# A change to a kernel

A Trainium2 kernel in Tile. Each change is traced through the code before it is run; then its result is given, and at the end why.

## The reference

~~~python
import jax, jax.numpy as jnp
from jax import lax
import numpy as np
D_MODEL = 2048
BATCH = 1
SEQ = 512
DEPTH = 2
PLE_DIM = 256
EPS = 1e-6
MIX = D_MODEL
CHUNK = 128
A_HEAD = 128
A_WIDTH = MIX // 4
A_HEADS = A_WIDTH // A_HEAD
B_GROUP = 128
B_WIDTH = MIX // 4
B_GROUPS = B_WIDTH // B_GROUP
CONV_W = 3
C_WIDTH = MIX - A_WIDTH - B_WIDTH
C_V = 128
C_HEADS = C_WIDTH // C_V
C_NOPE = 128
C_ROPE = 64
KV_RANK = 512
ROPE_BASE = 10000.0
Q_BLOCK = 128
IN_SPLITS = (A_WIDTH, A_WIDTH, A_WIDTH,
             B_WIDTH, B_WIDTH, B_WIDTH, B_WIDTH,
             C_HEADS * (C_NOPE + C_ROPE), KV_RANK, C_ROPE, C_WIDTH)
IN_WIDTH = 3 * A_WIDTH + 4 * B_WIDTH + C_HEADS * (C_NOPE + C_ROPE) + KV_RANK + C_ROPE + C_WIDTH
kernel_name = 'hybrid_sgu_shortconv_mla_encoder'
def rms_norm(x, g):
    x32 = x.astype(jnp.float32)
    y = x32 * lax.rsqrt(jnp.mean(x32 * x32, axis=-1, keepdims=True) + EPS)
    return y.astype(x.dtype) * g
def rope_tables(positions):
    inv = 1.0 / (ROPE_BASE ** (jnp.arange(0, C_ROPE, 2, dtype=jnp.float32) / C_ROPE))
    ang = positions.astype(jnp.float32)[..., None] * inv
    return jnp.cos(ang), jnp.sin(ang)
def apply_rope(x, cos, sin):
    half = x.shape[-1] // 2
    x1, x2 = x[..., :half], x[..., half:]
    out = jnp.concatenate([x1 * cos - x2 * sin, x2 * cos + x1 * sin], axis=-1)
    return out.astype(x.dtype)
def spatial_gating(u, v, z, v_gain, w_s, b_s):
    bsz, s_len, _ = u.shape
    v = rms_norm(v.reshape(bsz, s_len, A_HEADS, A_HEAD), v_gain)
    vc = v.reshape(bsz, s_len // CHUNK, CHUNK, A_HEADS, A_HEAD)
    s = jnp.einsum('hnm,bkmhc->bknhc', w_s, vc) + b_s.T[None, None, :, :, None]
    return u * s.reshape(bsz, s_len, A_WIDTH) * jax.nn.silu(z)
def short_conv(gate_b, gate_c, h, z, conv_w, conv_b):
    s_len = h.shape[1]
    pad = CONV_W // 2
    xp = jnp.pad(gate_c * h, ((0, 0), (pad, pad), (0, 0)))
    y = conv_b + sum(xp[:, j:j + s_len] * conv_w[j] for j in range(CONV_W))
    return gate_b * y * jax.nn.silu(z)
def latent_attention(q, c_kv, k_rope, z, cos, sin, kv_gain, w_ukv, qn_g, qr_g, kn_g, kr_g):
    bsz, s_len, _ = q.shape
    q = q.reshape(bsz, s_len, C_HEADS, C_NOPE + C_ROPE)
    q_nope = rms_norm(q[..., :C_NOPE], qn_g)
    q_rope = apply_rope(rms_norm(q[..., C_NOPE:], qr_g), cos[:, :, None], sin[:, :, None])
    kv = (rms_norm(c_kv, kv_gain) @ w_ukv).reshape(bsz, s_len, C_HEADS, C_NOPE + C_V)
    k_nope = rms_norm(kv[..., :C_NOPE], kn_g)
    v = kv[..., C_NOPE:]
    k_r = apply_rope(rms_norm(k_rope, kr_g), cos, sin)
    scale = (C_NOPE + C_ROPE) ** -0.5
    n_blk = s_len // Q_BLOCK
    def to_blocks(t):
        return jnp.moveaxis(t.reshape(bsz, n_blk, Q_BLOCK, *t.shape[2:]), 1, 0)
    def attend(blk):
        qn, qr = blk
        s = jnp.einsum('bqhd,bkhd->bhqk', qn, k_nope) + jnp.einsum('bqhr,bkr->bhqk', qr, k_r)
        w = jax.nn.softmax(s.astype(jnp.float32) * scale, axis=-1).astype(v.dtype)
        return jnp.einsum('bhqk,bkhd->bqhd', w, v)
    o = lax.map(attend, (to_blocks(q_nope), to_blocks(q_rope)))
    o = jnp.moveaxis(o, 0, 1).reshape(bsz, s_len, C_WIDTH)
    return o * jax.nn.silu(z)
def setup_inputs(seed: int = 0) -> dict:
    key = jax.random.key(seed)
    ks = jax.random.split(key, 24)
    f32 = jnp.float32
    def nrm(k, shape, scale):
        return jax.random.normal(k, shape, f32) * scale
    def gain(k, shape):
        return 1.0 + 0.01 * jax.random.normal(k, shape, f32)
    return {
        'x': jax.random.normal(ks[0], (BATCH, SEQ, D_MODEL), f32),
        'p': jax.random.normal(ks[1], (DEPTH, BATCH, SEQ, PLE_DIM), f32),
        'positions': jnp.broadcast_to(jnp.arange(SEQ, dtype=jnp.int32), (BATCH, SEQ)),
        'attn_norm': gain(ks[2], (DEPTH, D_MODEL)),
        'w_in': nrm(ks[3], (DEPTH, D_MODEL, IN_WIDTH), D_MODEL ** -0.5),
        'sgu_norm': gain(ks[4], (DEPTH, A_HEADS, A_HEAD)),
        'w_spatial': nrm(ks[5], (DEPTH, A_HEADS, CHUNK, CHUNK), CHUNK ** -0.5),
        'b_spatial': gain(ks[6], (DEPTH, A_HEADS, CHUNK)),
        'conv_w': nrm(ks[7], (DEPTH, CONV_W, B_WIDTH), CONV_W ** -0.5),
        'conv_b': nrm(ks[8], (DEPTH, B_WIDTH), 0.01),
        'kv_norm': gain(ks[9], (DEPTH, KV_RANK)),
        'w_ukv': nrm(ks[10], (DEPTH, KV_RANK, C_HEADS * (C_NOPE + C_V)), KV_RANK ** -0.5),
        'q_nope_norm': gain(ks[11], (DEPTH, C_NOPE)),
        'q_rope_norm': gain(ks[12], (DEPTH, C_ROPE)),
        'k_nope_norm': gain(ks[13], (DEPTH, C_NOPE)),
        'k_rope_norm': gain(ks[14], (DEPTH, C_ROPE)),
        'out_norm': gain(ks[15], (DEPTH, MIX)),
        'w_out': nrm(ks[16], (DEPTH, MIX, D_MODEL), MIX ** -0.5),
        'ple_norm': gain(ks[17], (DEPTH, D_MODEL)),
        'w_ple_gate': nrm(ks[18], (DEPTH, D_MODEL, D_MODEL), D_MODEL ** -0.5),
        'w_ple_proj': nrm(ks[19], (DEPTH, PLE_DIM, D_MODEL), PLE_DIM ** -0.5),
    }
def reference(x, p, positions, attn_norm, w_in, sgu_norm, w_spatial, b_spatial, conv_w, conv_b,
              kv_norm, w_ukv, q_nope_norm, q_rope_norm, k_nope_norm, k_rope_norm,
              out_norm, w_out, ple_norm, w_ple_gate, w_ple_proj):
    cos, sin = rope_tables(positions)
    split_pts = [int(c) for c in np.cumsum(IN_SPLITS)[:-1]]
    out_pts = [A_WIDTH, A_WIDTH + B_WIDTH]
    h = x
    for i in range(DEPTH):
        hn = rms_norm(h, attn_norm[i])
        proj = hn @ w_in[i]
        (a_u, a_v, a_z, b_b, b_c, b_h, b_z, c_q, c_kv, c_kr, c_z) = jnp.split(proj, split_pts, axis=-1)
        y_a = spatial_gating(a_u, a_v, a_z, sgu_norm[i], w_spatial[i], b_spatial[i])
        y_b = short_conv(b_b, b_c, b_h, b_z, conv_w[i], conv_b[i])
        y_c = latent_attention(c_q, c_kv, c_kr, c_z, cos, sin, kv_norm[i], w_ukv[i],
                               q_nope_norm[i], q_rope_norm[i], k_nope_norm[i], k_rope_norm[i])
        g_a, g_b, g_c = jnp.split(out_norm[i], out_pts)
        y = jnp.concatenate([rms_norm(y_a, g_a), rms_norm(y_b, g_b), rms_norm(y_c, g_c)], axis=-1)
        h = h + y @ w_out[i]
        gate = jax.nn.sigmoid(rms_norm(h, ple_norm[i]) @ w_ple_gate[i])
        h = h + gate * (p[i] @ w_ple_proj[i])
    return h
_drawn_inputs = setup_inputs
def setup_inputs(seed=0):
    import zlib
    import numpy as np
    out = dict(_drawn_inputs(seed))
    spreads = {}
    factors = {'attn_norm': 3.048,
     'sgu_norm': 23.067,
     'b_spatial': 23.205,
     'conv_b': 8.0,
     'kv_norm': 5.831,
     'q_nope_norm': 8.0,
     'q_rope_norm': 8.0,
     'k_nope_norm': 8.0,
     'k_rope_norm': 8.0,
     'out_norm': 5.685,
     'ple_norm': 64.0}
    for name, (base, spread) in spreads.items():
        noise = np.random.default_rng([zlib.crc32(name.encode()), seed]).standard_normal(out[name].shape)
        drawn = base * np.exp(spread * noise) if base else spread * noise
        out[name] = __import__('jax').numpy.asarray(drawn.astype(out[name].dtype))
    for name, factor in factors.items():
        out[name] = (out[name] * factor).astype(out[name].dtype)
    return out
~~~

## The kernel

This version passes the check below. Parts that the changes do not touch are left out, as marked.

~~~python
import math
from contextlib import ExitStack
import numpy as np
import concourse.bass as bass
import concourse.tile as tile
from concourse import mybir
from concourse.masks import make_identity
from concourse._compat import with_exitstack
F32 = mybir.dt.float32
F32R = mybir.dt.float32r
I32 = mybir.dt.int32
AF = mybir.ActivationFunctionType
ALU = mybir.AluOpType
AX = mybir.AxisListType
P = 128
S = 512
NT = S // P
D = 2048
KD = D // P
DEPTH = 2
HEADS = 8
NPAIR = HEADS // 2
NOPE, ROPE, VD = 128, 64, 128
HALF = ROPE // 2
RANK = 512
KR = RANK // P
KP = 2
EPS = 1e-6
SCALE = (NOPE + ROPE) ** -0.5
OFF_U, OFF_V, OFF_ZA = 0, 512, 1024
OFF_B, OFF_C, OFF_H, OFF_ZB = 1536, 2048, 2560, 3072
OFF_Q = 3584
OFF_KV = OFF_Q + HEADS * (NOPE + ROPE)
OFF_KR = OFF_KV + RANK
OFF_ZC = OFF_KR + ROPE
G512 = [OFF_ZA, OFF_U, OFF_ZB, OFF_C, OFF_H, OFF_B, OFF_ZC, OFF_ZC + 512]
I_ZA, I_U, I_ZB, I_C, I_H, I_B, I_ZC0, I_ZC1 = range(8)
FQ = 2 * (NOPE + ROPE)
FK = FQ + HALF
C_ATTN, C_PLE, C_OUT, C_KVN, C_QN, C_KN, C_CW, C_CB, C_BS = 0, 16, 32, 48, 52, 53, 54, 66, 70
NCOL = 74
R_SGU, R_QR, R_KR = 0, 512, 576
NROW = 640
INV_FREQ = [
# ... lines 45 to 49 left out
    0.003162277862429619, 0.0023713738191872835, 0.0017782794311642647, 0.0013335214462131262,
    0.0010000000474974513, 0.0007498941849917173, 0.000562341301701963, 0.00042169648804701865,
    0.0003162277862429619, 0.0002371373848291114, 0.00017782794020604342, 0.0001333521504420787,
]
TURNS = {2.0 ** 16: 0.37835047045272496, 2.0 ** 2: 0.6366197723675814}
NU = 60
ST, FN = (2, 2, 2, 1, 1), (1, 1, 0, 1, 0)
def _chunks(value, bits, n):
    out, rest = [], value
    for i in range(1, n + 1):
        step = 2.0 ** (-bits * i)
        c = math.floor(rest / step) * step
        out.append(c)
        rest -= c
    return out, rest
@with_exitstack
def trunk(ctx, tc, xT, pT, pos, freq, pars, rows, wsp, wckv, wv, w512, wq0, wq, wkv, wout, wgate, wple, outT):
    nc = tc.nc
    v, a, g, pe, sync = nc.vector, nc.scalar, nc.gpsimd, nc.tensor, nc.sync
    cst = ctx.enter_context(tc.tile_pool(name="cst", bufs=1))
    lay = ctx.enter_context(tc.tile_pool(name="lay", bufs=1))
    sml = ctx.enter_context(tc.tile_pool(name="sml", bufs=4))
    wst = ctx.enter_context(tc.tile_pool(name="wst", bufs=3))
    tmp = ctx.enter_context(tc.tile_pool(name="tmp", bufs=2))
    big = ctx.enter_context(tc.tile_pool(name="big", bufs=NU))
    psp = ctx.enter_context(tc.tile_pool(name="psp", bufs=8, space=bass.MemoryType.PSUM))
    drp = ctx.enter_context(tc.tile_pool(name="drp", bufs=1, space=bass.MemoryType.DRAM))
    cnt = [0]
    def nm(s):
        cnt[0] += 1
        return f"{s}{cnt[0]}"
    def U(s, dt=F32):
        return big.tile([P, S], dt, tag="u", name=nm(s))
    def T(s, tag, dt=F32):
        return tmp.tile([P, S], dt, tag=tag, name=nm(s), bufs=2)
    BANKS = {"mm": 2, "s": 3, "o": 1, "tr": 2}
    def bank(tag="tr"):
        return psp.tile([P, S], F32, tag=tag, name=nm(tag), bufs=BANKS[tag])
    def small(n, s="sm"):
        return sml.tile([P, n], F32, tag=f"{s}{n}", name=nm(s))
    W2, HS = 2 * S, S // 2
    ident = cst.tile([P, P], F32, name="ident")
    make_identity(nc, ident)
    ones = cst.tile([P, P], F32, name="ones")
    g.memset(ones, 1.0)
    mhalf = cst.tile([P, 32], F32, name="mhalf")
    g.memset(mhalf, -0.5)
    par = cst.tile([P, DEPTH * NCOL], F32, name="par")
    sync.dma_start(par, pars)
    warm = cst.tile([P, 1], F32, name="warm")
    a.activation(out=warm, in_=ones[:, 0:1], func=AF.Square)
    hdram = drp.tile([KD, P, S], F32, name="hdram")
    ydram = drp.tile([8, P, S], F32, name="ydram")
    mdram = drp.tile([KD, P, S], F32, name="mdram")
    def split(src, gain=None, hi=None, lo=None):
        if gain is None:
            a.copy(hi, src)
            v.tensor_tensor(out=lo, in0=src, in1=hi.bitcast(F32), op=ALU.subtract)
        else:
            a.activation(out=hi, in_=src, func=AF.Copy, scale=gain)
            v.scalar_tensor_tensor(out=lo, in0=src, scalar=gain, in1=hi.bitcast(F32),
                                   op0=ALU.mult, op1=ALU.subtract)
    def splitU(src, gain=None):
        hi, lo = U("hi", F32R), U("lo", F32R)
        split(src, gain, hi, lo)
        return hi, lo
    def wtile(s, tag, dt=F32):
        return wst.tile([P, W2], dt, tag=tag, name=nm(s), bufs={"R": 4, "raw": 4, "whi": 3, "wlo": 3}[tag])
    def parts(raw, n, tags=("whi", "wlo")):
        hi, lo = wtile("whi", tags[0], F32R), wtile("wlo", tags[1], F32R)
        split(raw[:, :n], None, hi[:, :n], lo[:, :n])
        return hi, lo
    def weight(load, n=2 * S, tags=("whi", "wlo")):
        raw = wtile("raw", "raw")
        load(raw)
        return parts(raw, n, tags)
    def kview(w, i, n, ft):
        return w.rearrange("p (f i c) -> p f i c", f=4, i=2)[:, :, i, :] if ft else w[:, i * n:(i + 1) * n]
    def like(ps, ft):
        return ps.rearrange("p (f c) -> p f c", f=4) if ft else ps
    def mm3(out, lh, ll, rh, rl, start, stop, **kw):
        pe.matmul(out, lh, rh, start=start, stop=False, **kw)
        pe.matmul(out, lh, rl, start=False, stop=False, **kw)
        pe.matmul(out, ll, rh, start=False, stop=stop, **kw)
    def ftload(w, u):
        return lambda raw: sync.dma_start(raw.rearrange("p (q c) -> p q c", q=2),
                                          w[2 * u:2 * u + 2].rearrange("q p c -> p q c"))
    class Stat:
        def __init__(self):
            self.acc = None
        def add(self, src):
            if self.acc is None:
                self.acc = tmp.tile([P, S], F32, tag="acc", name=nm("acc"), bufs=1)
                a.activation(out=self.acc, in_=src, func=AF.Square)
            else:
                sq = T("sq", "e2")
                a.activation(out=sq, in_=src, func=AF.Square)
                v.tensor_tensor(out=self.acc, in0=self.acc, in1=sq, op=ALU.add)
        def mean(self, n, eps=EPS):
            ps = bank()
            for t in range(NT):
                pe.matmul(ps[:, t:t + 1], self.acc[:, t * P:(t + 1) * P], ones[:, 0:1], start=True, stop=True)
            m = small(NT, "mean")
            v.tensor_scalar(out=m, in0=ps[:, 0:NT], scalar1=1.0 / n, scalar2=eps, op0=ALU.mult, op1=ALU.add)
            return m
    def rpow(m, n, out=None):
        r = small(n, "rs") if out is None else out
        g.tensor_tensor(out=r, in0=m, in1=mhalf[:, 0:n], op=ALU.pow)
        return r
    def rroot(m, n, count):
        g.tensor_scalar(out=m, in0=m, scalar1=1.0 / count, scalar2=EPS, op0=ALU.mult, op1=ALU.add)
        return rpow(m, n)
    def tokrow(r):
        d = T("diag", "e1")
        v.tensor_tensor(out=blocks(d), in0=ident.unsqueeze(1).to_broadcast([P, NT, P]),
                        in1=r.unsqueeze(2).to_broadcast([P, NT, P]), op=ALU.mult)
        ps = bank()
        pe.matmul(ps, ones, d, start=True, stop=True)
        rt = lay.tile([P, S], F32, tag="rT", name=nm("rT"), bufs=2)
        a.copy(rt, ps)
        return rt
    def blocks(t, n=4):
        return t.rearrange("p (b c) -> p b c", b=n)
    def scaled(x, r, n):
        x3 = blocks(x, n)
        v.tensor_tensor(out=x3, in0=x3, in1=r.unsqueeze(2).to_broadcast(list(x3.shape)), op=ALU.mult)
    def tables(res):
        W = NT * HALF
        pi = cst.tile([P, NT], I32, name="pi")
        g.dma_start(pi, pos)
        fr = cst.tile([P, HALF], F32, name="fr")
# ... lines 181 to 183 left out
        def w(s):
            return tmp.tile([P, W], F32, tag="rp", name=nm(s), bufs=4)
        def rnd(src, unit, s):
            m = 1.5 * 2.0 ** 23 * unit
            r = w(s)
            v.tensor_scalar(out=r, in0=src, scalar1=m, scalar2=None, op0=ALU.add)
            v.tensor_scalar(out=r, in0=r, scalar1=m, scalar2=None, op0=ALU.subtract)
            return r
# ... lines 192 to 228 left out
        sin = cst.tile([P, W], F32, name="sin")
# ... lines 230 to 233 left out
        cos = cst.tile([P, W], F32, name="cos")
        a.activation(out=cos, in_=ab, func=AF.Sin)
        res.extend((cos, sin))
    def rope_gains(row, cos, sin, scale, s):
        out = []
        for t, half in ((cos, 0), (sin, 1), (cos, 1), (sin, 0)):
            if isinstance(s, str):
                o = lay.tile([P, NT, HALF], F32, tag=f"{s}{len(out)}", name=nm(s))
# ... lines 242 to 249 left out
    def rope(x, tabs, nh, outs):
        c1, s2, c2, s1 = tabs
        def b(t):
            return t.unsqueeze(2).to_broadcast([P, NT, nh, HALF])
        x1, x2 = x[:, :, :, 0:HALF], x[:, :, :, HALF:ROPE]
        for lo, (xa, ta, xb, tb, op) in ((0, (x1, c1, x2, s2, ALU.subtract)), (HALF, (x2, c2, x1, s1, ALU.add))):
            m1 = tmp.tile([P, NT, nh, HALF], F32, tag="rp", name=nm("rp"), bufs=4)
            m2 = tmp.tile([P, NT, nh, HALF], F32, tag="rp", name=nm("rp"), bufs=4)
            v.tensor_tensor(out=m1, in0=xa, in1=b(ta), op=ALU.mult)
            v.tensor_tensor(out=m2, in0=xb, in1=b(tb), op=ALU.mult)
            for h in range(nh):
                v.tensor_tensor(out=outs[h][:, :, :, lo:lo + HALF],
                                in0=m1[:, :, h].unsqueeze(2).to_broadcast([P, NT, 2, HALF]),
                                in1=m2[:, :, h].unsqueeze(2).to_broadcast([P, NT, 2, HALF]), op=op)
    def transpose4(src):
        ps = bank()
        for t in range(NT):
            pe.transpose(ps[:, t * P:(t + 1) * P], src(t), ident)
        return ps
    col = lambda i, c: par[:, i * NCOL + c:i * NCOL + c + 1]
    class Operand:
        def __init__(self):
            self.x11, self.x21, self.x2, self.sa, self.sb = {}, {}, {}, {}, {}
        def put(self, k, src, gain):
            if k < KD // 2:
                for d, o in ((self.x11, 0), (self.x21, HS)):
                    t = U("xp", F32R)
                    split(src[:, o:o + HS], gain, t[:, 0:HS], t[:, HS:S])
                    d[k] = t
            else:
                self.x2[k - KD // 2] = splitU(src, gain)
        def plain(self, k, t):
            if k < KD // 2:
                x, o = (self.x11[k], t * P) if t < 2 else (self.x21[k], (t - 2) * P)
                return x[:, o:o + P], x[:, HS + o:HS + o + P]
            h, l = self.x2[k - KD // 2]
            return h[:, t * P:(t + 1) * P], l[:, t * P:(t + 1) * P]
        def combine(self, j, src, L):
            xa, xb = T("xa", "e1"), T("xb", "e5")
            for x, k in ((xa, j), (xb, j + KD // 2)):
                g.dma_start(x, src[k])
                a.activation(out=x, in_=x, func=AF.Copy, scale=col(L, C_ATTN + k))
            lo, up = slice(0, HS), slice(HS, S)
            v.tensor_tensor(out=xb[:, up], in0=xb[:, up], in1=xa[:, up], op=ALU.subtract)
            v.tensor_tensor(out=xa[:, up], in0=xa[:, lo], in1=xa[:, up], op=ALU.subtract)
            v.scalar_tensor_tensor(out=xa[:, lo], in0=xb[:, up], scalar=-1.0, in1=xa[:, lo],
                                   op0=ALU.mult, op1=ALU.subtract)
            v.scalar_tensor_tensor(out=xb[:, lo], in0=xa[:, lo], scalar=-1.0, in1=xb[:, lo],
                                   op0=ALU.mult, op1=ALU.subtract)
            self.sa[j], self.sb[j] = splitU(xa), splitU(xb)
        def get(self, name, k, t):
            o = t * P
            if name == "A11":
                x = self.x11[k]
                return x[:, o:o + P], x[:, HS + o:HS + o + P]
            d, off = {"A12": (self.x2, 0), "A22": (self.x2, HS), "S2": (self.sa, 0), "S3": (self.sa, HS),
                      "S4": (self.sb, 0), "S1": (self.sb, HS)}[name]
            h, l = d[k]
            return h[:, off + o:off + o + P], l[:, off + o:off + o + P]
    st = Stat()
    X = Operand()
    def load0(k):
        t = T("x", "e7")
        a.dma_start(t, xT[k])
        X.put(k, t, col(0, C_ATTN + k))
        st.add(t)
    trig = []
    for L in range(DEPTH):
        C = lambda c: col(L, c)
        row = lay.tile([P, NROW - R_QR], F32, tag="row", name=nm("row"))
        g.dma_start(row, rows[L, R_QR:].partition_broadcast(P))
        src = xT if L == 0 else hdram
        def ft(gi):
            def load(kk, raw):
                o = slice(kk % 2 * HS, (kk % 2 + 1) * HS)
                sync.dma_start(raw.rearrange("p (f c) -> p f c", f=4),
                               w512[L, gi, :, kk // 2, :, o].rearrange("f p c -> p f c"))
            return load, True
        def rowsof(*pieces):
            n = sum(p[2] for p in pieces)
            def load(kk, raw):
                d = raw[:, :2 * n].rearrange("p (i c) -> p i c", i=2)
                at = 0
                for w, o, c in pieces:
                    sync.dma_start(d[:, :, at:at + c], w[2 * kk:2 * kk + 2, :, o:o + c].rearrange("i p c -> p i c"))
                    at += c
            return load, False
        def spill(s):
            return drp.tile([NT, P, S], F32, name=nm(s))
        def fetch(dst, sp, c):
            g.dma_start(dst.rearrange("p (t c) -> p t c", t=NT), sp[:, :, c].rearrange("t p c -> p t c"))
        pb = {("c", t): bank(tg) for t, tg in zip(range(NT), ("mm", "mm", "tr", "tr"))}
        pb.update({("h", t): bank(tg) for t, tg in zip(range(NT), ("s", "s", "s", "o"))})
        blk = {"c": I_C, "h": I_H}
        def first(b):
            raw = wtile("raw", "raw")
            hi, lo = wtile("whi", "whi", F32R), wtile("wlo", "wlo", F32R)
            for i in range(2):
                sync.dma_start(kview(raw, i, S, True),
                               w512[L, blk[b], :, 0, :, i * P:(i + 1) * P].rearrange("f p c -> p f c"))
                split(*(kview(x, i, S, True) for x in (raw,)), None, kview(hi, i, S, True), kview(lo, i, S, True))
            return hi, lo
# ... lines 352 to 371 left out
        rN = lay.tile([P, NT], F32, tag="rN", name=nm("rN"))
        rpow(st.mean(D), NT, rN)
        rM = lay.tile([P, NT], F32, tag="rM", name=nm("rM"))
# ... lines 375 to 382 left out
        SLOTS = [("mm", "mm"), ("s", "s"), ("s", "o")]
        turn = [0]
        def pair(b0, b1, n, out, step):
# ... lines 386 to 389 left out
            def product(bk, name, w, kk, first=False):
                wh, wl = w
                for i in range(2):
                    for t in range(2):
                        ah, al = X.get(name, 2 * kk + i, t)
                        mm3(like(bk[t][:, :n], ftl), ah, al, kview(wh, i, n, ftl), kview(wl, i, n, ftl),
                            first and kk + i == 0, kk == KK - 1 and i == 1, skip_group_check=True)
                step()
            def pr(raw):
                return parts(raw, n2)
            def load(ld, kk, tag="raw"):
                raw = wtile("raw", tag)
                ld(kk, raw)
                return raw
            def add(x, y):
                v.tensor_tensor(out=x[:, :n2], in0=x[:, :n2], in1=y[:, :n2], op=ALU.add)
            def copied(bk, tag, r, o):
                cp = [T("ev", tag)[:, :n] for _ in range(2)]
                for t in range(2):
                    a.activation(out=cp[t], in_=bk[t][:, :n], func=AF.Copy, scale=r[:, o + t:o + t + 1])
                return cp
            def plus(cp, bk, r, o):
                for t in range(2):
                    v.scalar_tensor_tensor(out=cp[t], in0=bk[t][:, :n], scalar=r[:, o + t:o + t + 1], in1=cp[t],
                                           op0=ALU.mult, op1=ALU.add)
            bx = [bank(t) for t in tx]
            R = []
# ... lines 417 to 462 left out
            for t in range(2):
                out(0, 2 + t, c7[t])
        tasks = []
        def step(n=1):
            while tasks and n:
                try:
                    next(tasks[0])
                    n -= 1
                except StopIteration:
                    tasks.pop(0)
        def to(*sps):
            def out(j, t, x):
                sp, n = sps[j]
                g.dma_start(sp[t][:, :n], x[:, :n])
            return out
        def combos(ks):
            for k in ks:
                X.combine(k, src, L)
                yield
        bd, zbd, ud, zad, vd, ckd = (spill(s) for s in ("bd", "zbd", "ud", "zad", "vd", "ckd"))
        qd = [spill("qd") for _ in range(NPAIR)]
        zcd = [spill("zcd") for _ in range(2)]
        rows_ab = {}
        ycd = drp.tile([4, P, S], F32, name=nm("ycd"))
        cols = [slice(f * P, (f + 1) * P) for f in range(4)]
        def get(s, sp, f):
            x = U(s)
            fetch(x, sp, cols[f])
            return x
        def task_conv():
            x = get("ch", chd, 0)
            yield
            yield
            yield
            for f in range(4):
                w = lambda j: C(C_CW + 4 * j + f)
                ps = transpose4(lambda t: x[:, t * P:(t + 1) * P])
                y = U("yc")
                a.activation(out=y, in_=ps, func=AF.Identity, scale=w(1), bias=C(C_CB + f))
                yield
                v.scalar_tensor_tensor(out=y[:, 1:S], in0=ps[:, 0:S - 1], scalar=w(0), in1=y[:, 1:S],
                                       op0=ALU.mult, op1=ALU.add)
                if f < 3:
                    x = get("ch", chd, f + 1)
                yield
                v.scalar_tensor_tensor(out=y[:, 0:S - 1], in0=ps[:, 1:S], scalar=w(2), in1=y[:, 0:S - 1],
                                       op0=ALU.mult, op1=ALU.add)
                g.dma_start(ycd[f], y)
                yield
                yield
        def task_b():
            st_b = Stat()
            b, z = get("b", bd, 0), get("zb", zbd, 0)
            yield
            yield
            yield
            for f in range(4):
                a.activation(out=z, in_=z, func=AF.Silu)
                y = U("yb")
                g.dma_start(y, ycd[f])
                yield
                v.tensor_tensor(out=b, in0=b, in1=z, op=ALU.mult)
                if f < 3:
                    z = get("zb", zbd, f + 1)
                yield
                yield
                ps = transpose4(lambda t: b[:, t * P:(t + 1) * P])
                v.tensor_tensor(out=y, in0=y, in1=ps, op=ALU.mult)
                g.dma_start(ydram[4 + f], y)
                if f < 3:
                    b = get("b", bd, f + 1)
                yield
                st_b.add(y)
                yield
                yield
            rows_ab[4] = tokrow(rpow(st_b.mean(512), NT))
        def task_a():
            ss = small(2 * NT, "ssa")
            for half in range(2):
                for hp in range(2):
                    c = slice(hp * HS, (hp + 1) * HS)
                    def get(s, sp):
                        x = U(s)
                        g.dma_start(x.rearrange("p (t c) -> p t c", t=2),
                                    sp[2 * half:2 * half + 2, :, c].rearrange("t p c -> p t c"))
                        return x
                    y, z, vl = get("u", ud), get("za", zad), get("vn", vd)
                    yield
                    yield
                    yield
                    a.activation(out=z, in_=z, func=AF.Silu)
                    yield
                    v.tensor_tensor(out=y, in0=y, in1=z, op=ALU.mult)
                    vh = U("vh", F32R)
                    a.copy(vh, vl)
                    yield
                    v.tensor_tensor(out=vl.bitcast(F32R), in0=vl, in1=vh.bitcast(F32), op=ALU.subtract)
                    wsh, wsl = weight(lambda raw: sync.dma_start(raw[:, 0:HS], wsp[L][:, c]), HS)
                    four = lambda x: x.rearrange("p (t h c) -> p t h c", t=2, h=2)
                    yield
                    ps = bank()
                    for h in range(2):
                        m = slice(h * P, (h + 1) * P)
                        mm3(ps[:, h * HS:(h + 1) * HS].rearrange("p (t c) -> p t c", t=2), wsh[:, m], wsl[:, m],
                            four(vh)[:, :, h, :], four(vl.bitcast(F32R))[:, :, h, :], True, True)
                    for h in range(2):
                        yh = four(y)[:, :, h, :]
                        v.scalar_tensor_tensor(out=yh, in0=ps[:, h * HS:(h + 1) * HS].rearrange("p (t c) -> p t c", t=2),
                                               scalar=C(C_BS + 2 * hp + h), in1=yh, op0=ALU.add, op1=ALU.mult)
                    yield
                    for t in range(2):
                        i = (2 * half + t) * 2 + hp
                        a.activation(out=ps[:, t * HS:(t + 1) * HS], in_=y[:, t * HS:(t + 1) * HS], func=AF.Square,
                                     accum_out=ss[:, i:i + 1])
                    yield
                    ps = bank()
                    for h in range(2):
                        for t in range(2):
                            o = (2 * h + t) * P
                            pe.transpose(ps[:, o:o + P], four(y)[:, t, h, :], ident)
                    x = U("ya")
                    a.copy(x, ps)
                    g.dma_start(ydram[2 * hp:2 * hp + 2, :, half * HS:(half + 1) * HS].rearrange("h p s -> p h s"),
                                x.rearrange("p (h s) -> p h s", h=2))
                    yield
            m = small(NT, "mean")
            s2 = ss.rearrange("p (t h) -> p t h", h=2)
            v.tensor_tensor(out=m, in0=s2[:, :, 0], in1=s2[:, :, 1], op=ALU.add)
            rows_ab[0] = tokrow(rroot(m, NT, 512))
# ... lines 592 to 614 left out
        qtab, ktab = [], []
        def task_kr():
            xk, sq = U("xk")[:, 0:NT * ROPE], U("sq")
            for i in range(2):
                g.dma_start(blocks(xk)[:, :, i * HALF:(i + 1) * HALF], qd[i][:, :, FQ:FK].rearrange("t p c -> p t c"))
            qtab.extend(rope_gains(row[:, 0:ROPE], *trig, SCALE, "qt"))
            yield
            kt = U("kt")
            ktab.extend(rope_gains(row[:, R_KR - R_QR:], *trig, 1.0, kt))
            yield
            yield
            a.activation(out=sq[:, 0:NT * ROPE], in_=xk, func=AF.Square)
            m = small(4, "ms")
            v.tensor_reduce(out=m, in_=blocks(sq[:, 0:NT * ROPE]), axis=AX.X, op=ALU.add)
            r = rroot(m, NT, ROPE)
            yield
            scaled(xk, r, NT)
            d = sq.rearrange("p (t d c) -> p t d c", t=NT, d=2)
            rope(xk.rearrange("p (t h c) -> p t h c", t=NT, h=1), ktab, 1, [d])
            yield
            ps = transpose4(lambda t: d[:, t].rearrange("p d c -> p (d c)"))
            krh, krl = U("krh", F32R), U("krl", F32R)
            a.copy(krh, ps)
            v.tensor_tensor(out=krl[0:ROPE], in0=ps[0:ROPE], in1=krh[0:ROPE].bitcast(F32), op=ALU.subtract)
            g.memset(krl[ROPE:P].bitcast(F32), 0.0)
            keys.extend((krh, krl))
        def task_ck():
            for f in range(KR):
                x = T("ck", "e7")
                fetch(x, ckd, slice(f * P, (f + 1) * P))
                for _ in range(8 if f == 0 else 2):
                    yield
                ps = transpose4(lambda t: x[:, t * P:(t + 1) * P])
                ck.append(splitU(ps, C(C_KVN + f)))
        ys = [None] * KD
        def task_y():
            order = (4, 5, 6, 7, 0, 1, 2, 3)
            got = {}
            def get(i):
                if i < len(order):
                    got[i] = U("y")
                    g.dma_start(got[i], ydram[order[i]])
            get(0)
            get(1)
            yield
            for i, k in enumerate(order):
                y = got.pop(i)
                get(i + 2)
                yield
                v.tensor_tensor(out=y, in0=y, in1=rows_ab[k // 4 * 4], op=ALU.mult)
                ys[k] = splitU(y, C(C_OUT + k))
                yield
        def drain():
            while tasks:
                step()
        tasks.extend((combos((6, 7)), task_conv()))
        pair(ft(I_B), ft(I_ZB), 512, to((bd, 512), (zbd, 512)), step)
        drain()
        tasks.append(task_b())
        pair(ft(I_U), ft(I_ZA), 512, to((ud, 512), (zad, 512)), step)
        if L == 0:
            tasks.append(tables(trig))
        pair(rowsof((wv[L], 0, 512)), rowsof((wckv[L], 0, 512)), 512, out_v, step)
        drain()
        tasks.extend((task_a(), task_kr()))
        pair(rowsof((wq0[L], 0, FK)), rowsof((wq[L, 0], 0, FQ), (wq0[L], FK, HALF)), FK,
             to((qd[0], FK), (qd[1], FK)), step)
        pair(rowsof((wq[L, 1], 0, FQ)), rowsof((wq[L, 2], 0, FQ)), FQ, to((qd[2], FQ), (qd[3], FQ)), step)
        drain()
        def out_z(j, t, x):
            a.activation(out=x, in_=x, func=AF.Silu)
            g.dma_start(zcd[j][t], x)
        done = [0]
        def step6():
            done[0] += 1
            step(1 if done[0] <= 16 else 2)
        tasks.extend((task_ck(), task_y()))
        pair(ft(I_ZC0), ft(I_ZC1), 512, out_z, step6)
        drain()
        krh, krl = keys
# ... lines 695 to 698 left out
        def kv(h, tag="mm"):
            kn = U("kn")
            kvh, kvl = U("kvh", F32R), U("kvl", F32R)
            n = NOPE + VD
            wh, wl = weight(lambda r: sync.dma_start(r.rearrange("p (k c) -> p k c", k=2),
                                                     wkv[L, h].rearrange("k p c -> p k c")), tags=("R", "R"))
            for b in range(2):
                pb = bank(tag)
                for t in (2 * b, 2 * b + 1):
                    o = slice(t * P, (t + 1) * P)
                    ps = pb[:, t % 2 * n:(t % 2 + 1) * n]
                    for k in range(KR):
                        c = slice(k * n, (k + 1) * n)
                        mm3(ps, ck[k][0][:, o], ck[k][1][:, o], wh[:, c], wl[:, c], k == 0, k == KR - 1)
                o = slice(b * HS, (b + 1) * HS)
                two = lambda x: x.rearrange("p (t c) -> p t c", t=2)
                pn, pv = two(pb)[:, :, 0:NOPE], two(pb)[:, :, NOPE:n]
                sq = T("sq", "e5")[:, 0:HS]
                a.activation(out=two(sq), in_=pn, func=AF.Square)
                m = small(2, "ms")
                v.tensor_reduce(out=m, in_=two(sq), axis=AX.X, op=ALU.add)
                r = rroot(m, 2, NOPE)
                split(pv, None, two(kvh[:, o]), two(kvl[:, o]))
                v.tensor_tensor(out=two(kn[:, o]), in0=pn, in1=r.unsqueeze(2).to_broadcast([P, 2, NOPE]), op=ALU.mult)
                yield
            raw[h] = kn, kvh, kvl
        def kside(h):
            kn, kvh, kvl = raw.pop(h)
            ps = transpose4(lambda t: kn[:, t * P:(t + 1) * P])
            side[h] = [splitU(ps, C(C_KN)), kvh, kvl]
        def qload(h):
            p, o = h // 2, h % 2
            q, sq = U("qn"), U("sq")
            fetch(q, qd[p], slice(o * P, (o + 1) * P))
            a.activation(out=sq, in_=q, func=AF.Square)
            m = small(4, "ms")
            v.tensor_reduce(out=m, in_=blocks(sq), axis=AX.X, op=ALU.add)
            scaled(q, rroot(m, NT, P), NT)
            if o == 0:
                x = U("qr")
                fetch(x, qd[p], slice(2 * P, 3 * P))
                a.activation(out=sq, in_=x, func=AF.Square)
                m = small(8, "ms")
                v.tensor_reduce(out=m, in_=blocks(sq, 8), axis=AX.X, op=ALU.add)
                scaled(x, rroot(m, 8, ROPE), 8)
                qr[0] = x
            d = sq.rearrange("p (t d c) -> p t d c", t=NT, d=2)
            x = qr[0].rearrange("p (t h c) -> p t h c", t=NT, h=2)[:, :, o:o + 1]
            rope(x, qtab, 1, [d])
            qs[h] = q, d
            z = U("zc")
            fetch(z, zcd[h // 4], slice(h % 4 * P, (h % 4 + 1) * P))
            sz[h] = z
        def qside(h):
            q, d = qs.pop(h)
            ps = transpose4(lambda t: q[:, t * P:(t + 1) * P])
            qt = splitU(ps, qgain)
            ps = transpose4(lambda t: d[:, t].rearrange("p d c -> p (d c)"))
            q2 = U("q2", F32R)
            a.copy(q2, ps)
            v.tensor_tensor(out=q2[ROPE:P], in0=ps[ROPE:P], in1=q2[ROPE:P].bitcast(F32), op=ALU.subtract)
            side[h] += [qt, q2]
        def zside(h, half):
            z = sz[h][:, half * HS:(half + 1) * HS]
            scaled(z, rcs[h][:, 2 * half:2 * half + 2], 2)
            ps = bank()[:, 0:HS]
            for i in range(2):
                pe.transpose(ps[:, i * P:(i + 1) * P], z[:, i * P:(i + 1) * P], ident)
            a.copy(z, ps)
            return z
        st_c = Stat()
        def scores(h, half):
            (kh, kl), _, _, (qh, ql), q2 = side[h]
            pn = []
            if half == 0:
                rcs[h] = small(NT, "rc")
            for t in (2 * half, 2 * half + 1):
                o = slice(t * P, (t + 1) * P)
                ps = bank("s")
                pe.matmul(ps, qh[:, o], kh, start=True, stop=False)
                pe.matmul(ps, qh[:, o], kl, start=False, stop=False)
                pe.matmul(ps, ql[:, o], kh, start=False, stop=False)
                pe.matmul(ps, q2[:, o], krh, start=False, stop=False)
                pe.matmul(ps, q2[:, o], krl, start=False, stop=True)
                mx = small(1, "mx")
                v.tensor_reduce(out=mx, in_=ps, axis=AX.X, op=ALU.max, negate=True)
                e = U("e")
                sm = small(1, "sm")
                a.activation(out=e, in_=ps, func=AF.Exp, bias=mx, accum_out=sm)
                v.reciprocal(rcs[h][:, t:t + 1], sm)
                pn.append(e)
            return pn
        def weightsT(pn):
            out = []
            for jj in range(2):
                ps = bank()
                for j in range(2):
                    c = slice((2 * jj + j) * P, (2 * jj + j + 1) * P)
                    for i in range(2):
                        pe.transpose(ps[:, j * HS + i * P:j * HS + (i + 1) * P], pn[i][:, c], ident)
                out.append(splitU(ps))
            return out
        ybuf = [None]
        def values(h, half, pt2):
            _, vhh, vll, _, _ = side[h]
            if half == 0:
                ybuf[0] = U("yc")
            y = ybuf[0][:, half * HS:(half + 1) * HS]
            z = zside(h, half)
            po = bank("o")[:, 0:HS]
            for k in range(NT):
                ph, pl = pt2[k // 2]
                c, o = slice(k * P, (k + 1) * P), slice(k % 2 * HS, (k % 2 + 1) * HS)
                mm3(po, vhh[:, c], vll[:, c], ph[:, o], pl[:, o], k == 0, k == NT - 1)
            v.tensor_tensor(out=y, in0=po, in1=z, op=ALU.mult)
            if half:
                ys[8 + h] = splitU(ybuf[0], C(C_OUT + 8 + h))
                st_c.add(ybuf[0])
        def wout_part(f, half, ps, q, w):
            wh, wl = w
            for i in range(4):
                c = slice((4 * q + i) * P, (4 * q + i + 1) * P)
                k = 8 * half + 4 * q + i
                mm3(ps, wh[:, c], wl[:, c], ys[k][0], ys[k][1], k % 8 == 0, k % 8 == 7)
        def fillers():
            for f in range(KD):
                ps = bank("mm")
                w = weight(ftload(wout[L, f], 0))
                for q in range(2):
                    wout_part(f, 0, ps, q, w)
                    if q == 1:
                        t = T("old", "e7")
                        g.dma_start(t, src[f])
                        v.tensor_tensor(out=t, in0=ps, in1=t, op=ALU.add)
                        sync.dma_start(mdram[f], t)
                    yield
        fl = fillers()
        def F(n=1):
            for _ in range(n):
                next(fl, None)
# ... lines 839 to 850 left out
        next(gen2)
        F(ST[3])
        next(gen2, None)
        gen = kv(2)
        pn = scores(0, 0)
        qload(1)
        F(ST[4])
        fl_n = FN
        for h in range(HEADS):
            more = h + 1 < HEADS
            p0 = weightsT(pn)
            pn = scores(h, 1)
            next(gen, None)
            F(fl_n[0])
            values(h, 0, p0)
            if more:
                kside(h + 1)
            F(fl_n[1])
            if more:
                qside(h + 1)
            next(gen, None)
            F(fl_n[2])
            p1 = weightsT(pn)
            if more:
                pn = scores(h + 1, 0)
            next(gen, None)
            if h + 2 < HEADS:
                qload(h + 2)
            gen = kv(h + 3) if h + 3 < HEADS else iter(())
            F(fl_n[3])
            values(h, 1, p1)
            side.pop(h)
            sz.pop(h)
            F(fl_n[4])
        F(64)
        st_p = Stat()
        hs, xs = [], []
        pt = []
        for k in range(KP):
# ... lines 890 to 892 left out
            split(t, None, w[:, 0:S], w[:, S:W2])
            pt.append((w[:, 0:S], w[:, S:W2]))
        TAGS = ("mm", "s", "mm", "s", "s", "o")
        rC = [None]
        def ev_out(k, ps):
            t = T("mid", "e7")
            g.dma_start(t, mdram[k])
            if rC[0] is None:
                rC[0] = tokrow(rpow(st_c.mean(2 * 512), NT))
            hn = U("h")
            v.tensor_tensor(out=hn, in0=ps, in1=rC[0], op=ALU.mult)
            v.tensor_tensor(out=hn, in0=hn, in1=t, op=ALU.add)
            hs.append(hn)
            xs.append(splitU(hn, C(C_PLE + k)))
            st_p.add(hn)
        def groups(part, evac):
            for fs in [(0, 1, 2)] + [(f,) for f in range(3, KD)]:
                pss = {f: bank(TAGS[f % len(TAGS)]) for f in fs}
                ws = {}
                for u in range(2):
                    for f in fs:
                        part(f, u, pss[f], ws)
                        if u:
                            evac(f, pss[f])
        def out_part(f, u, ps, ws):
            if u == 0:
                ws[f] = weight(ftload(wout[L, f], 1))
            wout_part(f, 1, ps, u, ws[f])
# ... lines 921 to 923 left out
        X = Operand()
# ... lines 925 to 947 left out
        def gate_part(f, u, ps, ws):
            wh, wl = weight(ftload(wgate[L, f], u))
            for i in range(8):
                c = slice(i * P, (i + 1) * P)
                k = 8 * u + i
                mm3(ps, wh[:, c], wl[:, c], xs[k][0], xs[k][1], k == 0, k == KD - 1)
        groups(gate_part, ev_gate)
def _ftiles(w):
    k, n = w.shape
    return np.ascontiguousarray(w.reshape(k // 512, 4, P, n // P, P).transpose(3, 0, 2, 1, 4)).reshape(n // P, k // 512, P, 512)
def _layout(x, p, positions, attn_norm, w_in, sgu_norm, w_spatial, b_spatial, conv_w, conv_b,
            kv_norm, w_ukv, q_nope_norm, q_rope_norm, k_nope_norm, k_rope_norm,
            out_norm, w_out, ple_norm, w_ple_gate, w_ple_proj):
    A = {}
# ... lines 962 to 975 left out
    hq = NOPE + ROPE
    def pair(i, q):
        o = OFF_Q + 2 * q * hq
        w = w_in[i]
        parts = [w[:, o:o + NOPE], w[:, o + hq:o + hq + NOPE], w[:, o + NOPE:o + hq], w[:, o + hq + NOPE:o + 2 * hq]]
        if q == 0:
            parts.append(w[:, OFF_KR:OFF_KR + ROPE])
        return np.concatenate(parts, 1).reshape(KD, P, -1)
# ... lines 984 to 992 left out
def kernel(**inputs):
# ... lines 994 to 998 left out
    for name, t in arrays.items():
        t = np.ascontiguousarray(t)
        feed[f"in_{name}_dram"] = t
        args.append(nc.dram_tensor(f"in_{name}_dram", t.shape, mybir.dt.from_np(t.dtype), kind="ExternalInput").ap())
    args.append(nc.dram_tensor("out_0_dram", (KD, P, S), F32, kind="ExternalOutput").ap())
# ... lines 1004 to 1008 left out
~~~

## The check

Each version is built for the chip and then run in the instruction-level simulator with its race detector on. The run must end, and the outputs must be finite and agree with the reference within bounds. A version can fail by a data race, a semaphore race, a deadlock, NaN or inf, wrong values, a read of memory that it has not written, or a refusal by the build. The simulator fills memory that was never written with NaN and refuses most reads of bytes that still belong to an earlier tile. Tile gives a tile its slot at its first write; tiles of one tag take their slots in the order in which the code first writes them, while other ready work may be reordered; a deadlock over slots is found when the kernel is built.

## Change 1, to the kernel above

~~~diff
--- before.py
+++ after.py
@@ -53,7 +53,7 @@
 ]
 TURNS = {2.0 ** 16: 0.37835047045272496, 2.0 ** 2: 0.6366197723675814}
 NU = 60
-ST, FN = (2, 2, 2, 1, 1), (1, 1, 0, 1, 0)
+ST, FN = (1, 2, 2, 1, 1), (1, 1, 0, 1, 0)
 def _chunks(value, bits, n):
     out, rest = [], value
     for i in range(1, n + 1):
@@ -137,12 +137,12 @@
     class Stat:
         def __init__(self):
             self.acc = None
-        def add(self, src):
+        def add(self, src, sq=None):
             if self.acc is None:
                 self.acc = tmp.tile([P, S], F32, tag="acc", name=nm("acc"), bufs=1)
                 a.activation(out=self.acc, in_=src, func=AF.Square)
             else:
-                sq = T("sq", "e2")
+                sq = T("sq", "e2") if sq is None else sq
                 a.activation(out=sq, in_=src, func=AF.Square)
                 v.tensor_tensor(out=self.acc, in0=self.acc, in1=sq, op=ALU.add)
         def mean(self, n, eps=EPS):
@@ -475,11 +475,21 @@
                 sp, n = sps[j]
                 g.dma_start(sp[t][:, :n], x[:, :n])
             return out
+        def gated(sp):
+            held = {}
+            def out(j, t, x):
+                if j:
+                    a.activation(out=x, in_=x, func=AF.Silu)
+                    held[t] = x
+                else:
+                    v.tensor_tensor(out=x, in0=x, in1=held.pop(t), op=ALU.mult)
+                    g.dma_start(sp[t], x)
+            return out
         def combos(ks):
             for k in ks:
                 X.combine(k, src, L)
                 yield
-        bd, zbd, ud, zad, vd, ckd = (spill(s) for s in ("bd", "zbd", "ud", "zad", "vd", "ckd"))
+        bd, ud, vd, ckd = (spill(s) for s in ("bd", "ud", "vd", "ckd"))
         qd = [spill("qd") for _ in range(NPAIR)]
         zcd = [spill("zcd") for _ in range(2)]
         rows_ab = {}
@@ -512,54 +522,56 @@
                 yield
         def task_b():
             st_b = Stat()
-            b, z = get("b", bd, 0), get("zb", zbd, 0)
-            yield
-            yield
-            yield
+            got = {}
+            def ask(f):
+                if f < 4:
+                    y = U("yb")
+                    g.dma_start(y, ycd[f])
+                    got[f] = get("b", bd, f), y
+            ask(0)
+            ask(1)
+            for _ in range(5):
+                yield
             for f in range(4):
-                a.activation(out=z, in_=z, func=AF.Silu)
-                y = U("yb")
-                g.dma_start(y, ycd[f])
-                yield
-                v.tensor_tensor(out=b, in0=b, in1=z, op=ALU.mult)
-                if f < 3:
-                    z = get("zb", zbd, f + 1)
-                yield
-                yield
+                b, y = got.pop(f)
                 ps = transpose4(lambda t: b[:, t * P:(t + 1) * P])
                 v.tensor_tensor(out=y, in0=y, in1=ps, op=ALU.mult)
+                yield
                 g.dma_start(ydram[4 + f], y)
-                if f < 3:
-                    b = get("b", bd, f + 1)
-                yield
-                st_b.add(y)
+                st_b.add(y, ps)
+                yield
+                ask(f + 2)
+                yield
                 yield
                 yield
             rows_ab[4] = tokrow(rpow(st_b.mean(512), NT))
         def task_a():
             ss = small(2 * NT, "ssa")
+            got = {}
+            def ask(i):
+                def get(s, sp):
+                    x = U(s)
+                    half, c = i // 2, slice(i % 2 * HS, (i % 2 + 1) * HS)
+                    g.dma_start(x.rearrange("p (t c) -> p t c", t=2),
+                                sp[2 * half:2 * half + 2, :, c].rearrange("t p c -> p t c"))
+                    return x
+                if i < 4:
+                    got[i] = get("u", ud), get("vn", vd)
+            ask(0)
+            for _ in range(5):
+                yield
             for half in range(2):
                 for hp in range(2):
                     c = slice(hp * HS, (hp + 1) * HS)
-                    def get(s, sp):
-                        x = U(s)
-                        g.dma_start(x.rearrange("p (t c) -> p t c", t=2),
-                                    sp[2 * half:2 * half + 2, :, c].rearrange("t p c -> p t c"))
-                        return x
-                    y, z, vl = get("u", ud), get("za", zad), get("vn", vd)
-                    yield
-                    yield
-                    yield
-                    a.activation(out=z, in_=z, func=AF.Silu)
-                    yield
-                    v.tensor_tensor(out=y, in0=y, in1=z, op=ALU.mult)
+                    y, vl = got.pop(2 * half + hp)
                     vh = U("vh", F32R)
                     a.copy(vh, vl)
                     yield
                     v.tensor_tensor(out=vl.bitcast(F32R), in0=vl, in1=vh.bitcast(F32), op=ALU.subtract)
+                    yield
                     wsh, wsl = weight(lambda raw: sync.dma_start(raw[:, 0:HS], wsp[L][:, c]), HS)
+                    yield
                     four = lambda x: x.rearrange("p (t h c) -> p t h c", t=2, h=2)
-                    yield
                     ps = bank()
                     for h in range(2):
                         m = slice(h * P, (h + 1) * P)
@@ -570,6 +582,7 @@
                         v.scalar_tensor_tensor(out=yh, in0=ps[:, h * HS:(h + 1) * HS].rearrange("p (t c) -> p t c", t=2),
                                                scalar=C(C_BS + 2 * hp + h), in1=yh, op0=ALU.add, op1=ALU.mult)
                     yield
+                    ask(2 * half + hp + 1)
                     for t in range(2):
                         i = (2 * half + t) * 2 + hp
                         a.activation(out=ps[:, t * HS:(t + 1) * HS], in_=y[:, t * HS:(t + 1) * HS], func=AF.Square,
@@ -668,17 +681,18 @@
             while tasks:
                 step()
         tasks.extend((combos((6, 7)), task_conv()))
-        pair(ft(I_B), ft(I_ZB), 512, to((bd, 512), (zbd, 512)), step)
+        pair(ft(I_B), ft(I_ZB), 512, gated(bd), step)
         drain()
         tasks.append(task_b())
-        pair(ft(I_U), ft(I_ZA), 512, to((ud, 512), (zad, 512)), step)
+        pair(ft(I_U), ft(I_ZA), 512, gated(ud), step)
         if L == 0:
             tasks.append(tables(trig))
         pair(rowsof((wv[L], 0, 512)), rowsof((wckv[L], 0, 512)), 512, out_v, step)
         drain()
-        tasks.extend((task_a(), task_kr()))
+        tasks.append(task_a())
         pair(rowsof((wq0[L], 0, FK)), rowsof((wq[L, 0], 0, FQ), (wq0[L], FK, HALF)), FK,
              to((qd[0], FK), (qd[1], FK)), step)
+        tasks.append(task_kr())
         pair(rowsof((wq[L, 1], 0, FQ)), rowsof((wq[L, 2], 0, FQ)), FQ, to((qd[2], FQ), (qd[3], FQ)), step)
         drain()
         def out_z(j, t, x):
@@ -761,11 +775,12 @@
         def zside(h, half):
             z = sz[h][:, half * HS:(half + 1) * HS]
             scaled(z, rcs[h][:, 2 * half:2 * half + 2], 2)
-            ps = bank()[:, 0:HS]
+            pb = bank("o")
             for i in range(2):
-                pe.transpose(ps[:, i * P:(i + 1) * P], z[:, i * P:(i + 1) * P], ident)
-            a.copy(z, ps)
-            return z
+                o = HS + i * P
+                pe.transpose(pb[:, o:o + P], z[:, i * P:(i + 1) * P], ident)
+            a.copy(z, pb[:, HS:S])
+            return z, pb[:, 0:HS]
         st_c = Stat()
         def scores(h, half):
             (kh, kl), _, _, (qh, ql), q2 = side[h]
@@ -799,13 +814,11 @@
                 out.append(splitU(ps))
             return out
         ybuf = [None]
-        def values(h, half, pt2):
+        def values(h, half, pt2, z, po):
             _, vhh, vll, _, _ = side[h]
             if half == 0:
                 ybuf[0] = U("yc")
             y = ybuf[0][:, half * HS:(half + 1) * HS]
-            z = zside(h, half)
-            po = bank("o")[:, 0:HS]
             for k in range(NT):
                 ph, pl = pt2[k // 2]
                 c, o = slice(k * P, (k + 1) * P), slice(k % 2 * HS, (k % 2 + 1) * HS)
@@ -861,8 +874,9 @@
             p0 = weightsT(pn)
             pn = scores(h, 1)
             next(gen, None)
+            zo = zside(h, 0)
             F(fl_n[0])
-            values(h, 0, p0)
+            values(h, 0, p0, *zo)
             if more:
                 kside(h + 1)
             F(fl_n[1])
@@ -877,8 +891,9 @@
             if h + 2 < HEADS:
                 qload(h + 2)
             gen = kv(h + 3) if h + 3 < HEADS else iter(())
+            zo = zside(h, 1)
             F(fl_n[3])
-            values(h, 1, p1)
+            values(h, 1, p1, *zo)
             side.pop(h)
             sz.pop(h)
             F(fl_n[4])
~~~

### Trace

**1. The diff, hunk by hunk.**
- `ST`: first entry 2 to 1, so one filler trip fewer early on.
- `Stat.add`: optional `sq` destination.
- `gated`: holds the j=1 tiles after Silu, multiplies into j=0, stores one spill. `zbd` and `zad` are gone.
- `task_b`: loads two ahead through `ask`, no `z`, Square written to the PSUM bank `ps` (tag "tr").
- `task_a`: loads one ahead, no `z`.
- Calls: `gated(bd)`, `gated(ud)`; `task_kr` is appended after the first q pair.
- `zside`: transposes go to columns 256:512 of an "o" bank; `values` uses columns 0:256 of the same bank. Both calls to `zside` move ahead of the fillers.

**2. Fillers.** Does the changed parity leave an "mm" bank open too long? `fillers` opens `bank("mm")` at q=0 and closes it after q=1. "mm" has 2 slots. An odd stop leaves one bank open. `kv` opens one and evacuates it before its `yield`, so one open plus one working is 2. The open filler also keeps one `whi`/`wlo` pair of 3, while `kv` takes `tags=("R", "R")`. All 32 trips still finish at `F(64)`. The count closes.

**3. Operands of `gated`.** `x` is `T("ev", tag)[:, :n]` with n=512, SBUF float32, so `v.tensor_tensor(out=x, in0=x, in1=held.pop(t))` is a legal 128x512 product and `sp[t]` matches it. Is `x` read again by `pair` after `out`, now that it is altered in place? `out_z` already runs `a.activation(out=x, in_=x, func=AF.Silu)` on tiles of both j through the same `pair`, so a later read of the unaltered value would already matter there.

**4. Order of j in `gated`.** `held.pop(t)` needs out(1, t) before out(0, t). The printed end is `out(0, 2 + t, c7[t])`, so for t=2,3 the j=0 tile comes last. For t=0,1 the order is in the left-out part of `pair`, as are the tags of the held tiles. A reversed order would raise at build; a held tag of 2 slots asked for again could stall. Neither can be decided here, so a residual risk remains. One printed fact helps: `st_b.add(y, ps)` removes the "e2" request that a held tile could have met. `diag` in `tokrow` still asks for "e1", as does `xa` in `combine`, but `combos((6, 7))` runs in the first two steps of its pair.

**5. Algebra.** `y_b` becomes transpose(b·silu(z))·conv, and `y_a` becomes (s + bias)·(u·silu(z)). Both only reorder the reference's product. `task_a` reads `ud` and `vd`, each written by an earlier `pair`; `task_b` reads `bd` likewise and `ycd`, written by `task_conv`, which `drain()` finishes first.

**6. `u` slots, 60 in all.** Operands during the pairs: `x11` 8, `x2` 16, `sa` 16, `sb` 16, which is 56. `x21` serves only `plain`, absent from `get`. So 4 remain.
- `task_b`: `ask(0)` and `ask(1)` take yb, b, yb, b: 4, total 60. At f=0 `b` ends with the transposes and `y` with `st_b.add`; only then comes `ask(2)` with 2 more. At f=1 the same for `ask(3)`; at f=2,3 nothing is asked for. The peak is 60 exactly.
- `task_a`: u, vn, vh is 3. After the matmuls vn and vh are dead, `ask` adds 2 to y: 3; `ya` makes 4. The next trip's `vh` follows the last use of y and `ya`. The peak is again 60.
- `task_kr` runs after `task_a` in the list, with xk, sq, kt: 3; krh and krl follow the last use of xk and kt.

It fits with nothing to spare. A `u` tile in the hidden part of `pair` or in `out_v` cannot be excluded. By count `task_b` has 25 yields, and a pair has 7 products of 4 steps, 28, so it ends before the `out_v` pair.

**7. `task_kr` moved.** It reads columns FQ:FK of `qd[0]` and `qd[1]`, stored by the first q pair. The task is appended only after that pair returns, so no read precedes its write. `task_a` has 5 + 24 = 29 yields, two more resumes than the 28 steps, so it runs on into the second pair, and both are over by `drain()`. `rows_ab[0]`, `keys` and `qtab` are ready before `task_y` and the attention.

**8. `ps` in `task_b`.** The bank is written by transposes, read by VectorE, overwritten by ScalarE's Square and read by VectorE with `acc` in SBUF. That is one PSUM input and 4-byte writes, which the Trainium skill's PSUM page allows. At f=0 the `acc` branch ignores `sq`. One "tr" bank of 2 stays held over a yield, leaving one for other work. Tile orders the accesses by their data.

**9. The shared "o" bank.** Can the start flag of `mm3(po, ...)` destroy the transposed z? The Trainium skill's PSUM page says that first_mm clears bits over the whole bank and not data, and `a.copy(z, pb[:, HS:S])` has read the data earlier in the code. Does that ScalarE read collide with the matmul's write to the same bank? Tile serializes two engines on one bank, so the matmul waits for the copy. The 4-step sum over k starts only at k=0, and no transpose enters the bank in between: fillers use "mm", `weightsT` and `kside` use "tr".

**10. One "o" slot.** `zside(h, 0)` takes it, `values(h, 0)` releases it with `v.tensor_tensor(out=y, in0=po, in1=z)`, then `zside(h, 1)` takes it. No second "o" request lies between within a head. At h=7 the same holds, and `ev_out` groups come after.

**11. Inputs of the early `zside`.** `zside(h, 0)` reads `rcs[h][:, 0:2]`, written by `scores(h, 0)` before. `zside(h, 1)` reads columns 2:4, written by `scores(h, 1)` earlier in the same trip. `sz[h]` comes from `qload(h)`, and `sz.pop(h)` still follows `values(h, 1)`. `rc4` has 4 slots with two heads live.

**12. Weighing.** No printed line leads to a fault. The riskiest new access is the "o" bank shared by z and `po`; the copy into `z` ahead of the first matmul closes it. Left open are the order of j in `pair` and the zero slack in tag "u", either of which would show while building. The forecast is a pass, with a build-time stall as the next candidate.

Verdict before the run: it passes the check (chance of passing: 77 in 100).

### Result

The version passed the check.

## Why change 1 passed

A near version produced NaN or inf:

~~~text
NonfiniteError: qd172_891 has 16384 nan elements, 100%
~~~

From that version to this one:

~~~diff
--- before.py
+++ after.py
@@ -569,4 +569,5 @@
                     yield
                     v.tensor_tensor(out=vl.bitcast(F32R), in0=vl, in1=vh.bitcast(F32), op=ALU.subtract)
+                    yield
                     wsh, wsl = weight(lambda raw: sync.dma_start(raw[:, 0:HS], wsp[L][:, c]), HS)
                     yield
@@ -689,7 +690,8 @@
         pair(rowsof((wv[L], 0, 512)), rowsof((wckv[L], 0, 512)), 512, out_v, step)
         drain()
-        tasks.extend((task_a(), task_kr()))
+        tasks.append(task_a())
         pair(rowsof((wq0[L], 0, FK)), rowsof((wq[L, 0], 0, FQ), (wq0[L], FK, HALF)), FK,
              to((qd[0], FK), (qd[1], FK)), step)
+        tasks.append(task_kr())
         pair(rowsof((wq[L, 1], 0, FQ)), rowsof((wq[L, 2], 0, FQ)), FQ, to((qd[2], FQ), (qd[3], FQ)), step)
         drain()
~~~

The easiest break was the start of `task_kr`. It reads `qd[i][:, :, FQ:FK]` for `i` 0 and 1, columns that the first q `pair` stores. The passing version calls `tasks.append(task_kr())` after that `pair` returns, so the stores stand before the reads in the code and Tile orders them.

The near version queued both tasks ahead of that pair. Its `task_a` had 5 yields a trip: 5 + 4·5 = 25. `step` pops a finished generator and goes straight on to the next, so `task_kr` began at step 26. The pair gives 28 steps (seven names in `get`, four `kk` each; the loop itself is left out). The read of `qd[0]` was thus written before its stores, and Tile could only take these stores as later overwrites.

The message fits: 4·128·32 = 16384 elements, exactly `NT`×`P`×`HALF`, all NaN, so none of the slice was written. Whether qd172 is `qd[0]` or `qd[1]` is not named; likely `qd[0]`, whose stores `pair` writes last.

The kernel before the change also queued both tasks, but its `task_a` had 9 yields a trip, 36 in all, past the 28 steps. The rule, a read must follow its write in code order, comes from the code and the message.

The trace in hindsight. The forecast was right. Step 7 decided it: "The task is appended only after that pair returns, so no read precedes its write." Its counts hold: 5 + 4·6 = 29 yields, hence 30 resumes, two more than 28.

Step 12 named the shared "o" bank as the riskiest access; the near version shows that step 7's read was the one easily lost.

Step 4 rested on the left-out part of `pair`, as did step 3 in part and the 28 in steps 6 and 7. The pass settles step 4's doubt about the order of j and the held tiles, and step 6's zero slack in "u", for this build and simulation. A chip run is not run.

To carry over. When work is taken out of a generator that is stepped by another loop, recount its yields against that loop's steps, and check that the next queued task still comes after the stores it reads; Tile orders accesses as the code writes them.
